# A change to a kernel

A Trainium2 kernel in raw Bass. Each change is traced through the code before it is run; then its result is given, and at the end why.

## The inputs

From the reference program:

~~~python
D_MODEL = 1024
BATCH = 1
SEQ = 512
DEPTH = 2
DEC_BATCH = 8
DEC_SEQ = 4
PAST_LEN = 256
PAGE_SIZE = 128
N_MIXERS = 2
N_ATTN_LAYERS = (DEPTH + 1) // 2
N_SSD_LAYERS = DEPTH // 2
DILATED_GROUPS = ((128, 1), (512, 4), (2048, 16))
ATTN_Q_HEADS = 16
ATTN_KV_HEADS = 4
HEAD_DIM = 128
ATTN_WIDTH = ATTN_Q_HEADS * HEAD_DIM
ATTN_KV_WIDTH = ATTN_KV_HEADS * HEAD_DIM
ATTN_SPLITS = [ATTN_WIDTH] * 3 + [ATTN_KV_WIDTH] * 3 + [ATTN_KV_WIDTH] * 3 + [ATTN_WIDTH]
ATTN_IN_DIM = sum(ATTN_SPLITS)
ROPE_THETA = 10000.0
SSD_D_INNER = 2 * D_MODEL
SSD_HEAD_DIM = 64
SSD_HEADS = SSD_D_INNER // SSD_HEAD_DIM
SSD_GROUPS = 4
SSD_HEADS_PER_GROUP = SSD_HEADS // SSD_GROUPS
SSD_STATE = 128
SSD_CONV = 4
SSD_CHUNK = 128
SSD_CONV_DIM = SSD_D_INNER + 2 * SSD_GROUPS * SSD_STATE
SSD_SPLITS = [SSD_D_INNER, SSD_CONV_DIM, SSD_HEADS]
SSD_IN_DIM = sum(SSD_SPLITS)
NORM_EPS = 1e-6
kernel_name = "hybrid_dilated_swa_mamba2_decoder_step"
_drawn_inputs = setup_inputs
def setup_inputs(seed: int = 0) -> dict:
    key = jax.random.key(seed)
    ks = jax.random.split(key, 20)
    f32 = jnp.float32
    def nrm(k, shape, scale):
        return scale * jax.random.normal(k, shape, f32)
    def kv_shape(win, batch, past):
        return (N_ATTN_LAYERS, batch, min(win, past), 2, ATTN_KV_HEADS, HEAD_DIM)
    dt0 = jnp.exp(jax.random.uniform(ks[15], (N_SSD_LAYERS, SSD_HEADS), f32,
                                     math.log(1e-3), math.log(1e-1)))
    return {
        "x_prompt": nrm(ks[0], (BATCH, SEQ, D_MODEL), 1.0),
        "x_sample": nrm(ks[1], (DEC_BATCH, DEC_SEQ, D_MODEL), 1.0),
        "cache_kv_w128": nrm(ks[2], kv_shape(DILATED_GROUPS[0][0], DEC_BATCH, PAST_LEN), 1.0),
        "cache_kv_w512": nrm(ks[3], kv_shape(DILATED_GROUPS[1][0], DEC_BATCH, PAST_LEN), 1.0),
        "cache_kv_w2048": nrm(ks[4], kv_shape(DILATED_GROUPS[2][0], DEC_BATCH, PAST_LEN), 1.0),
        "state_ssm": nrm(ks[5], (N_SSD_LAYERS, DEC_BATCH, SSD_HEADS, SSD_HEAD_DIM, SSD_STATE), 0.1),
        "state_conv": nrm(ks[6], (N_SSD_LAYERS, DEC_BATCH, SSD_CONV - 1, SSD_CONV_DIM), 1.0),
        "norm_pre": 1.0 + nrm(ks[7], (DEPTH, D_MODEL), 0.05),
        "norm_post": 1.0 + nrm(ks[8], (DEPTH, D_MODEL), 0.05),
        "attn_w_in": nrm(ks[9], (N_ATTN_LAYERS, D_MODEL, ATTN_IN_DIM), D_MODEL ** -0.5),
        "attn_w_out": nrm(ks[10], (N_ATTN_LAYERS, ATTN_WIDTH, D_MODEL), ATTN_WIDTH ** -0.5),
        "ssd_w_in": nrm(ks[11], (N_SSD_LAYERS, D_MODEL, SSD_IN_DIM), D_MODEL ** -0.5),
        "ssd_conv_w": nrm(ks[12], (N_SSD_LAYERS, SSD_CONV, SSD_CONV_DIM), SSD_CONV ** -0.5),
        "ssd_conv_b": nrm(ks[13], (N_SSD_LAYERS, SSD_CONV_DIM), 0.02),
        "ssd_dt_bias": dt0 + jnp.log(-jnp.expm1(-dt0)),
        "ssd_a_log": jnp.log(jax.random.uniform(ks[14], (N_SSD_LAYERS, SSD_HEADS), f32, 1.0, 16.0)),
        "ssd_d": 1.0 + nrm(ks[16], (N_SSD_LAYERS, SSD_HEADS), 0.1),
        "ssd_norm_w": 1.0 + nrm(ks[17], (N_SSD_LAYERS, SSD_D_INNER), 0.05),
        "ssd_w_out": nrm(ks[18], (N_SSD_LAYERS, SSD_D_INNER, D_MODEL), SSD_D_INNER ** -0.5),
    }
def setup_inputs(seed=0):
    import zlib
    import numpy as np
    out = dict(_drawn_inputs(seed))
    spreads = {}
    factors = {}
    for name, (base, spread) in spreads.items():
        noise = np.random.default_rng([zlib.crc32(name.encode()), seed]).standard_normal(out[name].shape)
        drawn = base * np.exp(spread * noise) if base else spread * noise
        out[name] = __import__('jax').numpy.asarray(drawn.astype(out[name].dtype))
    for name, factor in factors.items():
        out[name] = (out[name] * factor).astype(out[name].dtype)
    return out
~~~

## The kernel

This version passes the check below. Parts that the changes do not touch are left out, as marked.

~~~python
from contextlib import ExitStack
import numpy as np
import concourse.bass as bass
from concourse import mybir
F32 = mybir.dt.float32
F32R = mybir.dt.float32r
ALU = mybir.AluOpType
ACT = mybir.ActivationFunctionType
AX = mybir.AxisListType.X
P = 128
D = 1024
KD = D // P
SEQ = 512
NB, NT = 8, 4
NS = NB * NT
TOK = SEQ + NS
HALF = TOK // 2
TT = SEQ // P + 1
ROWS = [P] * (TT - 1) + [NS]
PAST = 256
HD = 128
# ... lines 22 to 33 left out
    def sb(self, name, shape, dt=F32):
        return self.ctx.enter_context(self.nc.sbuf_tensor(f"{self.tag}_{name}", shape, dt))
# ... lines 36 to 78 left out
def norm_phase(nc, tag, xt, ident, ident_dram, uhi, ulo, pre, src, ring, w_dram, w_at):
    w, whi, wlo = ring
    with ExitStack() as ctx:
# ... lines 82 to 109 left out
        def _(pool):
            for r in range(PAIR):
# ... lines 112 to 114 left out
                pool.tensor_tensor(wlo[:, r], w[:, r], whi[:, r].bitcast(F32), ALU.subtract).then_inc(parted, 1)
# ... lines 116 to 127 left out
        def _(act):
            for step in range(TT + 2):
# ... lines 130 to 140 left out
                if step >= 2:
                    i, r = step - 2, ROWS[step - 2]
                    act.wait_ge(turned_ready, i + 1)
                    act.activation(uhi[:, :, span[i]].rearrange("p (a k) c -> p a k c", a=2),
                                   turned[:, i % 2, :, 0:4 * r].rearrange("p a (k c) -> p a k c", k=4),
                                   ACT.Copy).then_inc(hi_ready, 1)
        @block.vector
        def _(dve):
            for step in range(TT + 2):
# ... lines 150 to 165 left out
                if step >= 2:
                    i, r = step - 2, ROWS[step - 2]
                    dve.wait_ge(hi_ready, i + 1)
                    dve.tensor_tensor(ulo[:, :, span[i]].rearrange("p (a k) c -> p a k c", a=2),
                                      turned[:, i % 2, :, 0:4 * r].rearrange("p a (k c) -> p a k c", k=4),
                                      uhi[:, :, span[i]].bitcast(F32).rearrange("p (a k) c -> p a k c", a=2),
                                      ALU.subtract).then_inc(lo_ready, 1)
def mix_phase(nc, tag, w_out, y_dram, xt, x_src, ident, post, dst, pre=None, uhi=None, ulo=None):
    with ExitStack() as ctx:
# ... lines 175 to 301 left out
        def _(act):
            def evacuate(o, r):
# ... lines 304 to 306 left out
                act.activation(two(fm[:, r]), halves(acc[:, r]), ACT.Copy).then_inc(fm_ready, 1)
# ... lines 308 to 315 left out
            for k in range(KI):
                if k % CK == 0:
                    act.wait_ge(part_in[k // CK], 16)
                    at = slice(k * P, (k + CK) * P)
                    act.activation(whi[:, 0, at], w[:, 0, at], ACT.Copy).then_inc(whi_ready, 1)
                act.wait_ge(y_in[k % YS], 16 * (k // YS) + 16)
                act.activation(yhi[:, k, :], y[:, k % YS], ACT.Copy).then_inc(yhi_ready, 1)
            act.wait_ge(w_in[1], 16)
            act.activation(whi[:, 1], w[:, 1], ACT.Copy).then_inc(whi_ready, 1)
# ... lines 325 to 327 left out
            act.activation(whi[:, 0], w[:, 0], ACT.Copy).then_inc(whi_ready, 1)
            act.wait_ge(cleared, 1)
            with act.Fori(0, KD // 2 - 2) as i:
                for o, r in ((2 * i + 1, 1), (2 * i + 2, 0)):
                    evacuate(o, r)
                    act.wait_ge(w_in[r], 16 * (i + 2))
                    act.activation(whi[:, r], w[:, r], ACT.Copy).then_inc(whi_ready, 1)
                    square_rows(o - 1, 1 - r)
            for o in range(KD - 3, KD):
                evacuate(o, o % 2)
                if o == KD - 3:
                    act.wait_ge(w_in[1], 16 * (KD // 2))
                    act.activation(whi[:, 1], w[:, 1], ACT.Copy).then_inc(whi_ready, 1)
# ... lines 341 to 344 left out
            for step in range(TT + 3 if pre is not None else 0):
# ... lines 346 to 356 left out
                if step >= 3:
                    i, r = step - 3, ROWS[step - 3]
                    act.wait_ge(turned_ready, i + 1)
                    act.activation(uhi[:, :, span[i]].rearrange("p (a k) c -> p a k c", a=2),
                                   acc[:, i % 2, :, 0:4 * r].rearrange("p a (k c) -> p a k c", k=4),
                                   ACT.Copy).then_inc(hi_ready, 1)
        @block.vector
        def _(dve):
# ... lines 365 to 369 left out
            def w_low(n, r, at=slice(0, KI * P)):
                dve.wait_ge(whi_ready, n)
                dve.tensor_tensor(wlo[:, r, at], w[:, r, at], whi[:, r, at].bitcast(F32), ALU.subtract) \
# ... lines 373 to 375 left out
            for k in range(KI):
# ... lines 377 to 379 left out
                dve.tensor_tensor(ylo[:, k, :], y[:, k % YS], yhi[:, k, :].bitcast(F32), ALU.subtract).then_inc(ylo_ready, 1)
# ... lines 381 to 413 left out
            for step in range(TT + 3 if pre is not None else TT):
# ... lines 415 to 434 left out
                if step >= 3:
                    i, r = step - 3, ROWS[step - 3]
                    dve.wait_ge(hi_ready, i + 1)
                    dve.tensor_tensor(ulo[:, :, span[i]].rearrange("p (a k) c -> p a k c", a=2),
                                      acc[:, i % 2, :, 0:4 * r].rearrange("p a (k c) -> p a k c", k=4),
                                      uhi[:, :, span[i]].bitcast(F32).rearrange("p (a k) c -> p a k c", a=2),
                                      ALU.subtract).then_inc(lo_ready, 1)
# ... lines 442 to 509 left out
def attention_phase(nc, uhi, ulo, ident, ring, w_in_dram, tables, caches, y_dram, p_kv, s_kv):
    w, whi, wlo = ring
    plan = ATTN
    with ExitStack() as ctx:
# ... lines 514 to 829 left out
        def _(act):
            def w_high(g, t):
                act.wait_ge(w_in[t % PAIR], TILES // PAIR * 16 * g + 16 * (t // PAIR))
                act.activation(whi[:, t % PAIR], w[:, t % PAIR], ACT.Copy).then_inc(whi_ready, 1)
# ... lines 834 to 844 left out
            def copied(st, item, dst, src, signal, value):
                filled(act, st, item)
                act.activation(dst, src, ACT.Copy).then_inc(signal, 1)
# ... lines 848 to 850 left out
            def projected(g, t):
# ... lines 852 to 855 left out
                if what[0] == "V":
# ... lines 857 to 860 left out
                    for h, (a, z) in enumerate(((0, HALF), (HALF, SEQ))):
                        act.activation(order[:, a // d:z // d, :],
                                       proj[:, t % PAIR, h, 0:z - a].rearrange("p (m r) -> p m r", r=d), ACT.Copy)
                    act.activation(v[:, SEQ:TOK], proj[:, t % PAIR, 1, SEQ - HALF:HALF], ACT.Copy).then_inc(v_ready, 1)
                    act.wait_ge(v_ready, NW * g + what[1] + 1)
                    act.sem_inc(proj_free[t % PAIR], 1)
                if what[0] == "G":
                    if what[1] == 0:
                        act.wait_ge(y_stored, 16 * g)
                    act.activation(two(yg[:, what[1], :]), halves(proj[:, t % PAIR]), ACT.Copy).then_inc(gates_ready, 1)
                    act.wait_ge(gates_ready, NH * g + what[1] + 1)
                    act.sem_inc(proj_free[t % PAIR], 1)
            def stage(st):
                for t in range(TILES):
# ... lines 875 to 878 left out
                    for item, g in st.items(t):
# ... lines 880 to 912 left out
                        elif item[0] == "PC":
# ... lines 914 to 917 left out
                            act.activation(cached_t[:, 0:3, :], b[:, 0:3 * P].rearrange("p (c q) -> p c q", c=3), ACT.Copy)
                            act.activation(cached_t[0:64, 3, :], b[0:64, 3 * P:4 * P], ACT.Copy).then_inc(s_turned, 1)
# ... lines 920 to 941 left out
        def _(dve):
# ... lines 943 to 1015 left out
            def merge_windows(g):
# ... lines 1017 to 1025 left out
                then(dve.tensor_tensor(row_top[:, :, :], row_top[:, :, :], wide, ALU.subtract), 3)
# ... lines 1027 to 1100 left out
        def _(pool):
            def w_low(g, t):
                r = t % PAIR
                pool.wait_ge(whi_ready, TILES * g + t + 1)
                pool.tensor_tensor(wlo[:, r], w[:, r], whi[:, r].bitcast(F32), ALU.subtract).then_inc(wlo_ready, 1)
# ... lines 1106 to 1139 left out
HG = 8
PD = 64
GW = HG * PD
ST = 128
TAPS = 4
PRE = TAPS - 1
WIDE = SEQ + PRE + NB * (NT + PRE)
COMP = WIDE - PRE
PAR = NB * PRE + TAPS + 1
TAIL = PRE + NB * PRE
B_AT, C_AT, X_AT = 0, 5, (1, 2, 3, 4)
RUNS = ((B_AT, 1), (X_AT[0], 4), (C_AT, 1))
def ssd_columns(t, e):
    if t == B_AT:
        return 2 * INNER + e * ST
    if t == C_AT:
        return 2 * INNER + NG * ST + e * ST
    if t < XBC:
        return INNER + e * GW + X_AT.index(t) * P
    return e * GW + (t - XBC) * P
def channel(t, e):
    return ssd_columns(t, e) - INNER
SSD_AHEAD = {
    -1: [("PAR",)],
    6: [("BT",), ("AC",), ("AT",), ("AS",), ("X", 0), ("BS",), ("X", 1)],
    7: [("CB",), ("CS",), ("HT", 0), ("DEC",), ("HT", 1), ("X", 2), ("BA", 0)],
    8: [("BB", 0), ("HT", 2), ("YD", 0), ("HT", 3), ("ST", 0), ("HT", 4), ("HT", 5), ("TB",), ("BA", 1), ("BB", 1),
        ("YO", 1)],
    9: [("HT", 6), ("ST", 1), ("HT", 7), ("YD", 1), ("TX",), ("X", 3), ("X", 4), ("OQ",), ("BA", 2), ("BB", 2)],
}
SSD_BEHIND = {
    0: [("YO", 2), ("ST", 2), ("YD", 2), ("BA", 3), ("BB", 3), ("BA", 4), ("BB", 4), ("YO", 3)],
    1: [("ST", 3), ("YD", 3), ("YO", 4), ("YD", 4)],
    2: [("FS",), ("Z", 0), ("HN", 0), ("Z", 1), ("HN", 1)],
# ... lines 1174 to 1181 left out
def ssd_phase(nc, uhi, ulo, ident, w_in_dram, tables, params, states, y_dram, p_out, s_out_dram):
# ... lines 1183 to 1186 left out
    with ExitStack() as ctx:
# ... lines 1188 to 1192 left out
        own = m.sb("own", [NS, NB])
        pick_f = m.sb("pick_f", [HG, HG * P])
        pick = m.sb("pick", [HG, HG * P], F32R)
        spread = m.sb("spread", [HG, 4, P])
        zero = m.sb("zero", [P, 1])
        rows = m.sb("rows", [P, 3, NG * HG])
        a_neg = m.sb("a_neg", [P, NG * HG])
        w = m.sb("w", [P, PAIR, KD * P])
        whi = m.sb("whi", [P, PAIR, KD * P], F32R)
        wlo = m.sb("wlo", [P, PAIR, KD * P], F32R)
        wd = m.sb("wd", [P, KD, NG * HG])
        wdhi = m.sb("wdhi", [P, KD, NG * HG], F32R)
        wdlo = m.sb("wdlo", [P, KD, NG * HG], F32R)
        dt_f = m.sb("dt_f", [NG * HG, TOK])
        dt = m.sb("dt", [P, TT, NG * HG])
        dta = m.sb("dta", [P, TT, NG * HG])
        sp_a = m.sb("sp_a", [P, TT, NG * HG])
        sp_b = m.sb("sp_b", [P, TT, NG * HG])
        sp_c = m.sb("sp_c", [P, TT, NG * HG])
        dt_e = m.sb("dt_e", [P, TT, HG])
        dta_e = m.sb("dta_e", [P, TT, HG])
        d_e = m.sb("d_e", [P, HG])
        acs = m.sb("acs", [P, TT, HG])
        acs_exp = m.sb("acs_exp", [P, TT, HG])
        acs_f = m.sb("acs_f", [HG, TOK])
        acs_hi = m.sb("acs_hi", [HG, TOK], F32R)
        acs_lo = m.sb("acs_lo", [HG, TOK], F32R)
        last_exp = m.sb("last_exp", [HG, NB])
        decay_rows = m.sb("decay_rows", [P, 4, NB])
        par_rows = m.sb("par_rows", [PAR, XBC * P])
        par = m.sb("par", [P, XBC, PAR])
        raw = m.sb("raw", [P, WIDE])
        conv = m.sb("conv", [P, 2, WIDE])
        tails = m.sb("tails", [P, XBC, TAIL])
        tail_rows = m.sb("tail_rows", [TAIL, XBC * P])
        xbc = m.sb("xbc", [P, XBC, TOK])
# ... lines 1229 to 1234 stand in the diff
        x_dt = m.sb("x_dt", [P, 2, GW])
        x_end = m.sb("x_end", [P, 2, GW])
        x_d = m.sb("x_d", [P, 2, GW])
        decay = m.sb("decay", [P, 2, HG, P])
        to_end = m.sb("to_end", [P, 2, HG])
        chunk_decay = m.sb("chunk_decay", [P, 2, HG])
        state = m.sb("state", [P, GW])
        state_rows = m.sb("state_rows", [P, 4, ST])
        h0 = m.sb("h0", [P, 4, NB, ST])
        h0_t = m.sb("h0_t", [P, 2, 4 * P])
        off_t = m.sb("off_t", [P, 4 * NS])
        y = m.sb("y", [P, TT, GW])
        square = m.sb("square", [P, GW])
        stats = m.sb("stats", [P, 3, TT])
        proj = m.ps("proj", [P, PAIR, 2, 512])
        small = [m.ps(f"small{b}", [P, 512]) for b in range(BANKS)]
        held = m.ps("held", [P, 512])
        s = m.sem
        held_back = s("held_back")
        wd_in, consts_in, w_in, = s("wd_in"), s("consts_in"), [s(f"w_in{r}") for r in range(PAIR)]
        whi_ready, wlo_ready, proj_ready = s("whi_ready"), s("wlo_ready"), s("proj_ready")
        proj_free = [s(f"proj_free{r}") for r in range(PAIR)]
        small_ready = [s(f"small_ready{b}") for b in range(BANKS)]
        small_free = [s(f"small_free{b}") for b in range(BANKS)]
        setup = s("setup")
        setup_act = s("setup_act")
        setup_pe = s("setup_pe")
        pick_ready = s("pick_ready")
        par_in, h0_in, norm_in = s("par_in"), s("h0_in"), s("norm_in")
        slices_ready = s("slices_ready")
        par_ready, acs_ready, acs_exp_ready = s("par_ready"), s("acs_ready"), s("acs_exp_ready")
        acs_f_ready, acs_hi_ready, acs_lo_ready = s("acs_f_ready"), s("acs_hi_ready"), s("acs_lo_ready")
# ... lines 1267 to 1272 stand in the diff
        seg_ready, decay_ready, chunk_decay_ready = s("seg_ready"), s("decay_ready"), s("chunk_decay_ready")
        to_end_ready, weights_ready = s("to_end_ready"), s("weights_ready")
        state_step, state_ready = s("state_step"), s("state_ready")
        y_step, y_ready = s("y_step"), s("y_ready")
        tails_ready, tails_stored = s("tails_ready"), s("tails_stored")
        final_ready, final_stored = s("final_ready"), s("final_stored")
        h0_scaled, h0_new, h0_stored = s("h0_scaled"), s("h0_new"), s("h0_stored")
        z_silu, gated, squares, mean_ready, inv_ready, rstd_ready = \
            s("z_silu"), s("gated"), s("squares"), s("mean_ready"), s("inv_ready"), s("rstd_ready")
        normed, out_ready, y_stored = s("normed"), s("out_ready"), s("y_stored")
        block = ctx.enter_context(nc.Block())
        span = [slice(c * P, c * P + ROWS[c]) for c in range(TT)]
        def bank(st, item):
            return small[st.place(item)[0]]
        def filled(eng, st, item):
            b, ahead = st.place(item)
            eng.wait_ge(small_ready[b], ahead + 1)
        def hold(eng):
            eng.sem_inc(held_back, 1)
        def free(eng, st, item):
            eng.sem_inc(small_free[st.place(item)[0]], 1)
        def heads(ap):
            return ap.rearrange("p (h d) -> p h d", h=HG)
        def per_head(ap):
            return ap.unsqueeze(2).broadcast_to([ap.shape[0], HG, PD])
        @block.sync
        def _(sp):
            def load_w(e, t, slot):
                src = w_in_dram.rearrange("(k p) n -> p k n", p=P)[:, :, bass.ds(ssd_columns(t, e), P)]
                sp.dma_start(w[:, slot].rearrange("p (k n) -> p k n", k=KD), src).then_inc(w_in[slot], 16)
            consts = ((tri[:, :], tables["tri"]), (tri_s[:, :], tables["tri_s"]), (mask[:, :], tables["mask"]),
                      (mask_s[:, :], tables["mask_ss"]), (own[:, :], tables["own"]), (pick_f[:, :], tables["pick"]),
                      (spread[:, :, :], tables["spread"]))
            assert len(consts) == SSD_CONSTS
            def stage(st):
                e, g = st.head, st.tail
                for t in range(GT):
                    if t == 0 and e is not None:
                        sp.wait_ge(par_ready, e)
                        for k, n in RUNS:
                            lo, hi, at = k * P, (k + n) * P, bass.ds(channel(k, e), n * P)
                            past = state_conv[0].rearrange("n k c -> (n k) c")[:, at]
                            sp.dma_start(par_rows[0:NB * PRE, lo:hi], past).then_inc(par_in, 16)
                            sp.dma_start(par_rows[NB * PRE:NB * PRE + TAPS, lo:hi], conv_w[0][:, at]).then_inc(par_in, 16)
                            sp.dma_start(par_rows[NB * PRE + TAPS:PAR, lo:hi], conv_b[:, at]).then_inc(par_in, 16)
# ... lines 1318 to 1325 left out
                    if t == 4 and g is not None:
                        sp.wait_ge(final_ready, g + 1)
                        sp.dma_start(p_ssm[0, 0].rearrange("h p s -> (h p) s")[bass.ds(GW * g, GW)]
                                     .rearrange("(j q) s -> q j s", q=P), state_rows[:, :, :]).then_inc(final_stored, 16)
                        for j in range(4):
                            sp.wait_ge(h0_new, 8 * g + 2 * j + 2)
                            sp.dma_start(s_ssm[0].rearrange("n h p s -> (h p) n s")[bass.ds(GW * g + P * j, P)], h0[:, j]) \
# ... lines 1333 to 1335 left out
                    if t == 4 and e is not None:
                        sp.wait_ge(normed, TT * e)
                        sp.dma_start(norm_row[:, :], norm_w[0, bass.ds(GW * e, GW)].partition_broadcast(P)) \
                            .then_inc(norm_in, 16)
                        sp.wait_ge(h0_stored, 16 * 4 * e)
                        for j in range(4):
                            src = state_ssm[0].rearrange("n h p s -> (h p) n s")[bass.ds(GW * e + P * j, P)]
# ... lines 1343 to 1353 left out
            dt_in = ((wd[:, :, :], w_in_dram.rearrange("(k p) n -> p k n", p=P)[:, :, 2 * INNER + 2 * NG * ST:]),
# ... lines 1355 to 1369 left out
        def _(pe):
# ... lines 1371 to 1386 left out
            def item_(st, e, item):
# ... lines 1388 to 1410 left out
                elif what == "BT":
                    pe.wait_ge(xbc_ready, XBC * e + B_AT + 1)
                    for i in range(TT - 1):
                        last = turn(b[:, i * ST:(i + 1) * ST], xbc[:, B_AT, span[i]], ident[:, :])
                elif what == "BS":
                    last = turn(b[0:NS, 0:ST], xbc[:, B_AT, span[TT - 1]], ident[:, :])
# ... lines 1417 to 1421 left out
                elif what == "CS":
# ... lines 1423 to 1425 left out
                elif what == "DEC":
                    pe.wait_ge(last_exp_ready, e + 1)
                    for j in range(4):
                        last = pe.matmul(b[:, j * NB:(j + 1) * NB], spread[:, j, :], last_exp[:, :],
# ... lines 1430 to 1445 left out
                        last = turn(b[0:ROWS[c], j * P:(j + 1) * P], xbc[:, X_AT[j], span[c]], ident[:, :])
                elif what in ("BA", "BB"):
                    pe.wait_ge(acs_lo_ready, e + 1)
                    pe.wait_ge(pick_ready, 1)
                    r = ROWS[c]
                    for i in range(4):
                        h = i + (4 if what == "BB" else 0)
                        pe.matmul(b[0:P, i * r:(i + 1) * r], pick[:, h * P:(h + 1) * P], acs_hi[:, span[c]],
                                  start=True, stop=False)
                        last = pe.matmul(b[0:P, i * r:(i + 1) * r], pick[:, h * P:(h + 1) * P], acs_lo[:, span[c]],
                                         start=False, stop=True)
                elif what == "ST":
                    pe.wait_ge(x_end_ready, TT * e + c + 1)
                    pe.wait_ge(b_rows_ready, 2 * e + 1)
                    last = pe.matmul(b[:, :], b_rows[:, c, :], x_end[:, c % 2, :], start=True, stop=True)
                elif what == "YD":
                    pe.wait_ge(weights_ready, TT * e + c + 1)
                    pe.wait_ge(x_dt_ready, TT * e + c + 1)
                    r = ROWS[c]
                    if r < P:
                        hold(pe)
                    for h in range(HG):
                        last = pe.matmul(b[0:r, h * PD:(h + 1) * PD], decay[0:r, c % 2, h, 0:r],
                                         x_dt[0:r, c % 2, h * PD:(h + 1) * PD], start=True, stop=True)
                elif what == "YO":
                    if c < TT - 1:
                        pe.wait_ge(state_ready, 4 * e + c)
                        last = pe.matmul(b[:, :], xbc[:, C_AT, span[c]], state[:, :], start=True, stop=True)
                    else:
                        pe.wait_ge(off_t_ready, e + 1)
                        for j in range(4):
                            last = turn(b[0:NS, j * P:(j + 1) * P], off_t[:, j * NS:(j + 1) * NS], ident[:, :])
                elif what == "FS":
                    pe.wait_ge(state_ready, 4 * e + 4)
# ... lines 1480 to 1490 stand in the diff
                    for j in range(4):
                        last = turn(b[0:ROWS[c], j * P:(j + 1) * P], z[:, j, span[c]], ident[:, :])
                elif what == "YT":
                    pe.wait_ge(normed, TT * e + c + 1)
                    r = ROWS[c]
                    if r < P:
                        hold(pe)
                    for j in range(4):
                        last = turn(b[:, j * r:(j + 1) * r], y[0:r, c, j * P:(j + 1) * P], ident[0:r, 0:r])
                last.then_inc(small_ready[n], 1)
            def from_old(e, i):
                pe.wait_ge(h0_t_ready, 8 * e + i + 1)
                if i == 0:
                    pe.wait_ge(off_t_ready, e)
                for n in range(4):
                    seq = 4 * (i % 2) + n
                    at = (i // 2) * NS + NT * seq
                    last = pe.matmul(held[:, at:at + NT], h0_t[:, i % 2, n * P:(n + 1) * P],
                                     xbc[:, C_AT, SEQ + NT * seq:SEQ + NT * seq + NT], start=True, stop=True)
                last.then_inc(off_done, 1)
            def all_dt():
                pe.wait_ge(setup, 2)
                for kk in range(KD):
                    for a, b in ((wdhi, uhi), (wdhi, ulo), (wdlo, uhi)):
                        for h in range(2):
                            last = pe.matmul(small[1 + h][0:NG * HG, 0:HALF], a[:, kk, :], b[:, kk, h * HALF:(h + 1) * HALF],
                                             start=(kk == 0 and a is wdhi and b is uhi),
                                             stop=(kk == KD - 1 and a is wdlo))
                last.then_inc(setup_pe, 1)
            def turn_dt():
                pe.wait_ge(setup_act, 2)
                for c in range(TT):
                    last = turn(held[0:ROWS[c], c * NG * HG:(c + 1) * NG * HG], dt_f[:, span[c]],
                                ident[0:NG * HG, 0:NG * HG])
# ... lines 1525 to 1550 left out
        def _(act):
            def w_high(e, t):
                act.wait_ge(w_in[t % PAIR], GT // PAIR * 16 * e + 16 * (t // PAIR) + 16)
                act.activation(whi[:, t % PAIR], w[:, t % PAIR], ACT.Copy).then_inc(whi_ready, 1)
            def copied(st, item, dst, src, signal, value):
                filled(act, st, item)
                act.activation(dst, src, ACT.Copy).then_inc(signal, 1)
                act.wait_ge(signal, value)
                free(act, st, item)
            def raw_out(e, t):
# ... lines 1561 to 1563 left out
                act.activation(raw[:, PRE:PRE + HALF], x[:, 0, 0:HALF], ACT.Copy)
                act.activation(raw[:, PRE + HALF:PRE + SEQ], x[:, 1, 0:SEQ - HALF], ACT.Copy)
                new = raw[:, PRE + SEQ:WIDE].rearrange("p (n k) -> p n k", n=NB)[:, :, PRE:PRE + NT]
                act.activation(new, x[:, 1, SEQ - HALF:HALF].rearrange("p (n k) -> p n k", n=NB), ACT.Copy) \
# ... lines 1568 to 1570 left out
            def first_tap(e, t):
                act.wait_ge(past_ready, XBC * e + t + 1)
                act.activation(conv[:, 0, 0:COMP], raw[:, 0:COMP], ACT.Identity, scale=par[:, t, NB * PRE:NB * PRE + 1],
                               bias=par[:, t, PAR - 1:PAR]).then_inc(tap0_ready, 1)
            def silu(e, t):
                act.wait_ge(conv_ready, 3 * (XBC * e + t) + 3)
                act.activation(xbc[:, t, 0:SEQ], conv[:, 1, 0:SEQ], ACT.Silu)
                runs = conv[:, 1, SEQ + PRE:WIDE].rearrange("p (n k) -> p n k", n=NB)
                act.activation(xbc[:, t, SEQ:TOK].rearrange("p (n k) -> p n k", n=NB), runs[:, :, 0:NT], ACT.Silu) \
                    .then_inc(xbc_ready, 1)
            def all_dt():
                act.wait_ge(setup_pe, 1)
                for h in range(2):
                    last = act.activation(dt_f[:, h * HALF:(h + 1) * HALF], small[1 + h][0:NG * HG, 0:HALF], ACT.Copy)
                last.then_inc(setup_act, 1)
            def soften():
# ... lines 1587 to 1590 left out
                act.activation(pick[:, :], pick_f[:, :], ACT.Copy).then_inc(pick_ready, 1)
            for t in range(PAIR):
                w_high(0, t)
            act.wait_ge(wd_in, 16 * 4)
            act.activation(wdhi[:, :, :], wd[:, :, :], ACT.Copy).then_inc(setup_act, 1)
            def run(st, items):
                for item, e in items:
                    what = item[0]
                    c = item[1] if len(item) > 1 else None
                    b = bank(st, item) if what != "OQ" else None
                    if what == "PAR":
                        copied(st, item, par[:, :, :].rearrange("p t k -> p (t k)"), b[:, 0:XBC * PAR], par_ready, e + 1)
                    elif what == "AC":
                        filled(act, st, item)
                        act.wait_ge(y_ready, TT * e)
                        act.activation(acs[:, 0:TT - 1, :].rearrange("p c h -> p (c h)"), b[:, 0:(TT - 1) * HG], ACT.Copy)
                        act.activation(acs[0:NS, TT - 1, :], b[0:NS, (TT - 1) * HG:TT * HG], ACT.Copy)
                        act.activation(acs_exp[:, 0:TT - 1, :].rearrange("p c h -> p (c h)"), b[:, 0:(TT - 1) * HG], ACT.Exp)
                        act.activation(acs_exp[0:NS, TT - 1, :], b[0:NS, (TT - 1) * HG:TT * HG], ACT.Exp) \
                            .then_inc(acs_ready, 1)
                        act.wait_ge(acs_ready, e + 1)
                        free(act, st, item)
                    elif what == "AT":
                        act.wait_ge(acs_lo_ready, e)
                        copied(st, item, acs_f[:, 0:SEQ], b[0:HG, :], acs_f_ready, 2 * e + 1)
                    elif what == "AS":
                        filled(act, st, item)
                        act.activation(last_exp[:, :], b[0:HG, 0:NS].rearrange("p (n t) -> p n t", t=NT)[:, :, NT - 1],
                                       ACT.Exp).then_inc(last_exp_ready, 1)
                        copied(st, item, acs_f[:, SEQ:TOK], b[0:HG, 0:NS], acs_f_ready, 2 * e + 2)
                        act.activation(acs_hi[:, :], acs_f[:, :], ACT.Copy).then_inc(acs_hi_ready, 1)
                    elif what == "BT":
                        copied(st, item, b_rows[:, 0:TT - 1, :].rearrange("p c s -> p (c s)"), b[:, :], b_rows_ready, 2 * e + 1)
                    elif what == "BS":
# ... lines 1625 to 1630 stand in the diff
                        act.wait_ge(h0_scaled, 8 * e)
                        copied(st, item, decay_rows[:, :, :].rearrange("p j n -> p (j n)"), b[:, 0:4 * NB],
                               decay_rows_ready, e + 1)
                    elif what == "TB":
                        act.wait_ge(tails_stored, 16 * 2 * len(RUNS) * e)
                        copied(st, item, tail_rows[:, 0:4 * P], b[0:TAIL, :], tails_ready, 2 * e + 1)
                    elif what == "TX":
                        copied(st, item, tail_rows[:, 4 * P:], b[0:TAIL, 0:2 * P], tails_ready, 2 * e + 2)
                    elif what == "X":
                        act.wait_ge(x_d_ready, TT * e)
                        copied(st, item, x_rows[0:ROWS[c], c, :], b[0:ROWS[c], :], x_rows_ready, TT * e + c + 1)
                    elif what == "BB":
                        r = ROWS[c]
                        act.wait_ge(seg_ready, TT * e + c + 1)
                        if c < TT - 1:
                            for i, it in enumerate((("BA", c), ("BB", c))):
                                last = act.activation(chunk_decay[:, c % 2, 4 * i:4 * i + 4],
                                                      bank(st, it)[:, :].rearrange("p (h i) -> p h i", h=4)[:, :, P - 1],
                                                      ACT.Exp)
                            last.then_inc(chunk_decay_ready, 1)
                        act.activation(decay[0:r, c % 2, :, 0:r], decay[0:r, c % 2, :, 0:r], ACT.Exp) \
                            .then_inc(decay_ready, 1)
                    elif what == "OQ":
                        act.wait_ge(off_done, 8 * e + 8)
                        act.activation(off_t[:, :], held[:, 0:4 * NS], ACT.Copy).then_inc(off_t_ready, 1)
                    elif what == "FS":
                        act.wait_ge(final_stored, 16 * e)
                        copied(st, item, state_rows[:, :, :].rearrange("p j s -> p (j s)"), b[:, :], final_ready, e + 1)
                    elif what == "Z":
                        r = ROWS[c]
                        act.wait_ge(gated, TT * e + c + 1)
                        act.wait_ge(squares, TT * e + c)
                        act.activation(square[0:r, :], y[0:r, c, :], ACT.Square, accum_out=stats[0:r, 0, c:c + 1]) \
                            .then_inc(squares, 1)
# ... lines 1665 to 1671 left out
            def stage(st):
                h = st.head
                for t in range(-1, GT):
                    if t >= 0 and h is not None:
# ... lines 1676 to 1689 left out
                        else:
                            if t == XBC:
                                act.wait_ge(y_stored, 16 * h)
                            act.activation(two(z[:, t - XBC, :]), halves(proj[:, t % PAIR]), ACT.Copy).then_inc(z_ready, 1)
# ... lines 1694 to 1704 left out
        def _(dve):
# ... lines 1706 to 1713 left out
            then(dve.tensor_tensor(wdlo[:, :, :], wd[:, :, :], wdhi[:, :, :].bitcast(F32), ALU.subtract))
# ... lines 1715 to 1733 left out
                then(dve.tensor_scalar(poly, c_, 1.0 / 19, 1.0 / 17, ALU.mult, ALU.add))
                for k in (15, 13, 11, 9, 7, 5, 3, 1):
                    then(dve.tensor_tensor(poly, poly, c_, ALU.mult))
                    then(dve.tensor_scalar(poly, poly, 1.0 / k, None, ALU.add))
                then(dve.tensor_tensor(poly, poly, b_, ALU.mult))
                then(dve.scalar_tensor_tensor(out=poly, in0=poly, scalar=2.0, in1=a_, op0=ALU.mult, op1=ALU.add))
                dve.wait_ge(setup_act, 3)
                then(dve.tensor_scalar(a_neg[:, :], a_neg[:, :], -1.0, None, ALU.mult))
                then(dve.tensor_tensor(dta[:, :, :], poly, a_neg[:, :].unsqueeze(1).broadcast_to([P, TT, n]), ALU.mult))
                then(dve.memset(stats[:, :, :], 1.0))
            def taps(e, t):
                dve.wait_ge(tap0_ready, XBC * e + t + 1)
                dve.wait_ge(xbc_ready, XBC * e + t)
                at = 3 * (XBC * e + t)
                for k in range(1, TAPS):
                    dve.scalar_tensor_tensor(out=conv[:, k % 2, 0:COMP], in0=raw[:, k:k + COMP],
                                             scalar=par[:, t, NB * PRE + k:NB * PRE + k + 1],
                                             in1=conv[:, (k - 1) % 2, 0:COMP], op0=ALU.mult, op1=ALU.add) \
                        .then_inc(conv_ready, 1)
                    dve.wait_ge(conv_ready, at + k)
                dve.wait_ge(tail_ready, 2 * (XBC * e + t) + 2)
                dve.sem_inc(raw_free, 1)
            def run(st, items):
                for item, e in items:
                    what = item[0]
                    c = item[1] if len(item) > 1 else None
                    b = bank(st, item) if what != "OQ" else None
                    if what == "AS":
                        dve.wait_ge(acs_hi_ready, e + 1)
                        dve.tensor_tensor(acs_lo[:, :], acs_f[:, :], acs_hi[:, :].bitcast(F32), ALU.subtract) \
                            .then_inc(acs_lo_ready, 1)
                    elif what == "BS":
                        dve.wait_ge(b_rows_ready, 2 * e + 2)
                        dve.wait_ge(consts_in, 16 * SSD_CONSTS)
# ... lines 1768 to 1774 stand in the diff
                        dve.wait_ge(acs_ready, e + 1)
                        for i in range(4):
                            h = i + (4 if what == "BB" else 0)
                            last = dve.scalar_tensor_tensor(
                                out=decay[0:r, c % 2, h, 0:r], in0=b[0:r, i * r:(i + 1) * r],
                                scalar=acs[0:r, c, h:h + 1], in1=(mask if c < TT - 1 else mask_s)[0:r, 0:r],
                                op0=ALU.subtract, op1=ALU.add)
                        if what == "BB":
                            last.then_inc(seg_ready, 1)
                            dve.wait_ge(seg_ready, TT * e + c + 1)
                            if c < TT - 1:
                                dve.wait_ge(chunk_decay_ready, 4 * e + c + 1)
                            free(dve, st, ("BA", c))
                            free(dve, st, ("BB", c))
                            dve.wait_ge(decay_ready, TT * e + c + 1)
                            if c < TT - 1:
                                dve.tensor_copy(to_end[:, c % 2, :], decay[:, c % 2, :, P - 1]) \
                                    .then_inc(to_end_ready, 1)
                            else:
                                dve.tensor_reduce(to_end[0:NS, c % 2, :],
                                                  decay[0:NS, c % 2, :, NT - 1:NS:NT], AX, ALU.add) \
                                    .then_inc(to_end_ready, 1)
                            dve.wait_ge(to_end_ready, TT * e + c + 1)
                            dve.wait_ge(cb_ready, 2 * e + (1 if c < TT - 1 else 2))
                            dve.tensor_tensor(decay[0:r, c % 2, :, 0:r], decay[0:r, c % 2, :, 0:r],
                                              cb[0:r, c, 0:r].unsqueeze(1).broadcast_to([r, HG, r]), ALU.mult) \
                                .then_inc(weights_ready, 1)
                    elif what == "ST":
                        filled(dve, st, item)
                        if c == 0:
                            dve.tensor_copy(state[:, :], b[:, :]).then_inc(state_ready, 1)
                        else:
                            dve.wait_ge(chunk_decay_ready, 4 * e + c + 1)
                            dve.tensor_tensor(heads(state[:, :]), heads(state[:, :]),
# ... lines 1809 to 1820 left out
                    elif what == "YD":
# ... lines 1822 to 1842 left out
                    elif what == "HN":
                        j, half = c // 2, c % 2
                        filled(dve, st, item)
                        dve.wait_ge(h0_scaled, 8 * e + c + 1)
                        x = h0[:, j, 4 * half:4 * half + 4, :].rearrange("p n s -> p (n s)")
# ... lines 1848 to 1850 left out
                    elif what == "Z":
# ... lines 1852 to 1857 left out
                        if c == TT - 1:
                            dve.wait_ge(squares, TT * (e + 1))
                            dve.tensor_scalar(stats[:, 1, :], stats[:, 0, :], 1.0 / GW, EPS, ALU.mult, ALU.add) \
# ... lines 1861 to 1881 left out
                    if 0 <= t < XBC and st.head is not None:
                        taps(st.head, t)
                    if st.tail is None and t == 1:
                        soften()
                    run(st, st.rest(t))
            all_groups(dve, SSD, stage)
        @block.gpsimd
        def _(pool):
            def w_low(e, t):
                r = t % PAIR
                pool.wait_ge(whi_ready, GT * e + t + 1)
                pool.tensor_tensor(wlo[:, r], w[:, r], whi[:, r].bitcast(F32), ALU.subtract).then_inc(wlo_ready, 1)
            for t in range(PAIR):
                w_low(0, t)
            pool.wait_ge(setup, 1)
            def run(st, items):
                for item, e in items:
                    if item[0] == "BA":
                        c = item[1]
                        r = ROWS[c]
                        pool.wait_ge(x_rows_ready, TT * e + c + 1)
                        pool.wait_ge(slices_ready, 3 * e + 3)
                        pool.wait_ge(y_ready, TT * e + max(c - 1, 0))
                        pool.tensor_tensor(heads(x_dt[0:r, c % 2, :]), heads(x_rows[0:r, c, :]), per_head(dt_e[0:r, c, :]),
                                           ALU.mult).then_inc(x_dt_ready, 1)
                        pool.tensor_tensor(heads(x_d[0:r, c % 2, :]), heads(x_rows[0:r, c, :]), per_head(d_e[0:r, :]),
                                           ALU.mult).then_inc(x_d_ready, 1)
                    elif item[0] == "BB":
                        c = item[1]
                        r = ROWS[c]
                        pool.wait_ge(x_dt_ready, TT * e + c + 1)
                        pool.wait_ge(to_end_ready, TT * e + c + 1)
                        if c >= 2:
                            pool.wait_ge(state_ready, 4 * e + c - 1)
                        pool.tensor_tensor(heads(x_end[0:r, c % 2, :]), heads(x_dt[0:r, c % 2, :]),
                                           per_head(to_end[0:r, c % 2, :]), ALU.mult).then_inc(x_end_ready, 1)
                    elif item[0] == "HN":
                        c = item[1]
                        j, half = c // 2, c % 2
                        if c == 0:
                            pool.wait_ge(decay_rows_ready, e + 1)
                            pool.wait_ge(h0_t_ready, 8 * e + 8)
                        x = h0[:, j, 4 * half:4 * half + 4, :]
                        pool.tensor_tensor(x, x, decay_rows[:, j, 4 * half:4 * half + 4].unsqueeze(2)
                                           .broadcast_to([P, 4, ST]), ALU.mult).then_inc(h0_scaled, 1)
            def stage(st):
                h = st.head
                for t in range(-1, GT):
                    if 0 <= t < XBC and h is not None:
                        pool.wait_ge(raw_ready, XBC * h + t + 1)
                        if t == 0:
                            pool.wait_ge(par_ready, h + 1)
                        hold(pool)
                        runs = raw[:, PRE + SEQ:WIDE].rearrange("p (n k) -> p n k", n=NB)
                        pool.tensor_copy(runs[:, :, 0:PRE], par[:, t, 0:NB * PRE].rearrange("p (n k) -> p n k", n=NB)) \
                            .then_inc(past_ready, 1)
                    if t >= 0 and h is not None:
                        nxt = t + PAIR
                        w_low(h + nxt // GT, nxt % GT)
                    if 0 <= t < XBC and h is not None:
                        if t == 0:
                            pool.wait_ge(tails_ready, 2 * h)
                            hold(pool)
                        pool.tensor_copy(tails[:, t, 0:PRE], raw[:, SEQ:SEQ + PRE]).then_inc(tail_ready, 1)
                        pool.tensor_copy(tails[:, t, PRE:TAIL].rearrange("p (n k) -> p n k", n=NB), runs[:, :, NT:NT + PRE]) \
                            .then_inc(tail_ready, 1)
                    run(st, st.items(t))
            all_groups(pool, SSD, stage)
def build(nc, x, t, out, scratch):
    y_dram, h_dram, hs_dram = scratch
    pre, post = x["norm_pre"], x["norm_post"]
    ssd_params = (x["ssd_conv_w"], x["ssd_conv_b"], x["ssd_dt_bias"][0], x["ssd_a_log"][0], x["ssd_d"][0], x["ssd_norm_w"])
# ... lines 1954 to 1978 left out
def tables():
    half = HD // 2
    inv = (np.float32(10000.0) ** (-np.arange(half, dtype=np.float32) / np.float32(half))).astype(np.float32)
    pos = np.concatenate([np.arange(SEQ), np.tile(PAST + np.arange(NT), NB)]).astype(np.float32)
# ... lines 1983 to 2000 left out
    return {
# ... lines 2002 to 2007 left out
        "own": ones(si // NT == np.arange(NB)[None, :]),
# ... lines 2009 to 2014 left out
_OUTS = {
    "y_prompt": (1, SEQ, D), "y_sample": (NB, NT, D),
    "p_kv_w128": (1, 1, 128, 2, NG, HD), "p_kv_w512": (1, 1, SEQ, 2, NG, HD), "p_kv_w2048": (1, 1, SEQ, 2, NG, HD),
    "p_ssm": (1, 1, NG * HG, PD, ST), "p_conv": (1, 1, PRE, INNER + 2 * NG * ST),
    "s_kv_w128": (1, NB, 128, 2, NG, HD), "s_kv_w512": (1, NB, PAST + NT, 2, NG, HD),
    "s_kv_w2048": (1, NB, PAST + NT, 2, NG, HD),
    "s_ssm": (1, NB, NG * HG, PD, ST), "s_conv": (1, NB, PRE, INNER + 2 * NG * ST),
# ... lines 2022 to 2038 left out
~~~

## The check

Each version is built for the chip and then run in the instruction-level simulator with its race detector on. The run must end, and the outputs must be finite and agree with the reference within bounds. A version can fail by a data race, a semaphore race, a deadlock, NaN or inf, wrong values, a read of memory that it has not written, or a refusal by the build. The simulator fills memory that was never written with NaN and refuses most reads of bytes that still belong to an earlier tile. The race detector takes semaphore waits and drains, with what follows from them, as order. Queue order serves between TensorE's matmuls and transposes, except in the row-tile case below; on another engine it does not order a compute instruction's write after an earlier compute instruction's read, whatever the distance. It also counts as data races, when nothing orders them, two engines on one PSUM bank and 32-partition quadrant, reads included; two matmuls from different row tiles of one tiling mode into one bank and quadrant; and two Pool instructions in which different Q7 cores both read or both write the same 16 partitions, the cores being counted from each operand's start partition. A wait on an engine's compute instruction covers its earlier compute instructions. Most reads of SBUF or PSUM bytes last written under another tensor's name are refused, padding included.

## Change 1, to the kernel above

~~~diff
--- before.py
+++ after.py
@@ -1229,6 +1229,8 @@
         z = m.sb("z", [P, 4, TOK])
         b_rows = m.sb("b_rows", [P, TT, ST])
         b_own = m.sb("b_own", [NS, NB, ST])
+        b_parts = m.sb("b_parts", [3 * NS, NB * ST], F32R)
+        x_parts = m.sb("x_parts", [3 * NS, GW], F32R)
         cb = m.sb("cb", [P, TT, P])
         norm_row = m.sb("norm_row", [P, GW])
         x_rows = m.sb("x_rows", [P, TT, GW])
@@ -1267,6 +1269,7 @@
         last_exp_ready, decay_rows_ready = s("last_exp_ready"), s("decay_rows_ready")
         raw_ready, past_ready, tail_ready, raw_free = s("raw_ready"), s("past_ready"), s("tail_ready"), s("raw_free")
         tap0_ready, conv_ready, xbc_ready, z_ready = s("tap0_ready"), s("conv_ready"), s("xbc_ready"), s("z_ready")
+        b_hi_ready, b_lo_ready, x_hi_ready, x_lo_ready = s("b_hi_ready"), s("b_lo_ready"), s("x_hi_ready"), s("x_lo_ready")
         b_rows_ready, b_own_ready, cb_ready = s("b_rows_ready"), s("b_own_ready"), s("cb_ready")
         h0_t_ready, off_done, off_t_ready = s("h0_t_ready"), s("off_done"), s("off_t_ready")
         x_rows_ready, x_dt_ready, x_d_ready, x_end_ready = s("x_rows_ready"), s("x_dt_ready"), s("x_d_ready"), s("x_end_ready")
@@ -1480,11 +1483,10 @@
                     for j in range(4):
                         last = turn(b[:, j * P:(j + 1) * P], state[:, j * P:(j + 1) * P], ident[:, :])
                 elif what == "HN":
-                    pe.wait_ge(x_end_ready, TT * e + TT)
-                    pe.wait_ge(b_own_ready, e + 1)
+                    pe.wait_ge(x_lo_ready, e + 1)
+                    pe.wait_ge(b_lo_ready, e + 1)
                     j, half = c // 2, c % 2
-                    last = pe.matmul(b[:, :], x_end[0:NS, 0, j * P:(j + 1) * P],
-                                     b_own[:, 4 * half:4 * half + 4, :].rearrange("p n s -> p (n s)"),
+                    last = pe.matmul(b[:, :], x_parts[:, j * P:(j + 1) * P], b_parts[:, half * 512:(half + 1) * 512],
                                      start=True, stop=True)
                 elif what == "Z":
                     pe.wait_ge(z_silu, e + 1)
@@ -1625,6 +1627,15 @@
                         copied(st, item, b_rows[0:NS, TT - 1, :], b[0:NS, 0:ST], b_rows_ready, 2 * e + 2)
                     elif what == "CB":
                         copied(st, item, cb[:, 0:TT - 1, :].rearrange("p c i -> p (c i)"), b[:, :], cb_ready, 2 * e + 1)
+                        own_rows = b_own[:, :, :].rearrange("p n s -> p (n s)")
+                        act.wait_ge(b_own_ready, e + 1)
+                        act.activation(b_parts[0:NS, :], own_rows, ACT.Copy).then_inc(b_hi_ready, 1)
+                        act.activation(b_parts[2 * NS:3 * NS, :], own_rows, ACT.Copy).then_inc(b_hi_ready, 1)
+                    elif what == "YD":
+                        if c == TT - 1:
+                            act.wait_ge(x_end_ready, TT * e + TT)
+                            act.activation(x_parts[0:NS, :], x_end[0:NS, 0, :], ACT.Copy).then_inc(x_hi_ready, 1)
+                            act.activation(x_parts[NS:2 * NS, :], x_end[0:NS, 0, :], ACT.Copy).then_inc(x_hi_ready, 1)
                     elif what == "CS":
                         copied(st, item, cb[0:NS, TT - 1, 0:NS], b[0:NS, 0:NS], cb_ready, 2 * e + 2)
                     elif what == "DEC":
@@ -1768,7 +1779,15 @@
                         dve.tensor_tensor(b_own[:, :, :], b_rows[0:NS, TT - 1, :].unsqueeze(1).broadcast_to([NS, NB, ST]),
                                           own[:, :].unsqueeze(2).broadcast_to([NS, NB, ST]), ALU.mult) \
                             .then_inc(b_own_ready, 1)
+                    elif what == "FS":
+                        dve.wait_ge(x_hi_ready, 2 * e + 2)
+                        dve.tensor_tensor(x_parts[2 * NS:3 * NS, :], x_end[0:NS, 0, :], x_parts[0:NS, :].bitcast(F32),
+                                          ALU.subtract).then_inc(x_lo_ready, 1)
                     elif what in ("BA", "BB"):
+                        if what == "BA" and c == 0:
+                            dve.wait_ge(b_hi_ready, 2 * e + 2)
+                            dve.tensor_tensor(b_parts[NS:2 * NS, :], b_own[:, :, :].rearrange("p n s -> p (n s)"),
+                                              b_parts[0:NS, :].bitcast(F32), ALU.subtract).then_inc(b_lo_ready, 1)
                         r = ROWS[c]
                         filled(dve, st, item)
                         dve.wait_ge(consts_in, 16 * SSD_CONSTS)
~~~

### Trace

1. The diff, hunk by hunk.
   - Allocation adds `b_parts` [96, 1024] F32R (4096 B per partition) and `x_parts` [96, 512] F32R (2048 B).
   - Four semaphores are added: `b_hi_ready`, `b_lo_ready`, `x_hi_ready`, `x_lo_ready`.
   - PE `HN` replaces the fp32 matmul of `x_end` and `b_own` (K=32) by one over `x_parts` and `b_parts` (K=96), with new waits.
   - ACT `CB` gains a wait on `b_own_ready` and two copies into `b_parts` rows 0:32 and 64:96. A new ACT `YD` branch for c=4 fills `x_parts` rows 0:32 and 32:64.
   - DVE gains an `FS` branch (`x_parts` rows 64:96) and a step before `BA` 0 (`b_parts` rows 32:64).

2. Is the product right? `x_parts` holds hi, hi, lo. `b_parts` holds hi, lo, hi. The 96-row contraction gives xhi·bhi + xhi·blo + xlo·bhi, so only lo·lo is lost. For half=1, `b_parts[:, 512:1024]` is n=4..7 of the flattened [8, 128], the same columns as the old `4 * half:4 * half + 4`. The output is [128, 512], one 2 KiB bank. The `j` slice is unchanged. The values agree.

3. Are the operands legal? The ACT copies read partition 0 and write 0, 32 or 64, each over 32 partitions. Both DVE subtracts read two SBUF inputs starting at partition 0, in one quadrant, so the Vector page's warning about inputs in different quadrants does not apply. Shapes are [32, 1024] and [32, 512] on both sides, and `.bitcast(F32)` keeps 4 bytes. Both matmul operands are F32R, and each is written as F32R by ACT Copy or DVE subtract. That is the pattern of `whi` and `wlo`, which use the same two engines' writes or Pool's. All 96 rows of both are written. No PSUM operand is added outside the old bank.

4. Does space hold? The growth is 6144 B. Summing the printed SSD tensors per partition:
   - `own` to `a_neg`: 32+4096+4096+2048+4+384+128 = 10788.
   - `w`, `whi`, `wlo`: 24576. `wd` and its parts: 3072. `dt_f`: 2176. `dt` to `sp_c`: 3200. `dt_e` to `acs_exp`: 672. The `acs_f` trio: 6528. `last_exp` and `decay_rows`: 160. Running total 51172.
   - `par_rows` 3072, `par` 696, `raw` 2284, `conv` 4568, `tails` 648, `tail_rows` 3072, `xbc` 13056, `z` 8704: running total 87272.
   - `b_rows` 2560, `b_own` 4096, the new pair 6144, `cb` 2560, `norm_row` 2048, `x_rows` 10240, `x_dt`/`x_end`/`x_d` 12288, `decay` 8192, two small ones 128: running total 135528.
   - `state` and `state_rows` 4096, `h0` 16384, `h0_t` 4096, `off_t` 512, `y` 10240, `square` 2048, `stats` 60: 172964.
   The four triangle and mask tensors have their shapes left out; two of 512 B and two of 128 B give 174244. `uhi` and `ulo` at 8×544×4 would add 34816, and `ident` 512: 209572. The Trainium skill's SBUF page gives about 208 KiB usable, which leaves about 3,200 B. The build's outer allocations are left out. `xt` at 20480 B could not have been live even before the change, since 203428 + 20480 passes about 208 KiB. The sum fits, with small padding, but is tight and remains the unseen risk.

5. Can ACT block for ever at `CB`? It waits `b_own_ready` ≥ e+1. DVE increments it at `BS`, in slot 6, after `b_rows_ready` ≥ 2e+2, which ACT raises at its own `BS` in slot 6. `CB` is the first item of slot 7. `copied` frees the bank before the new wait, so PE is not held by it. DVE items before `BS` (`AS`) need `acs_hi_ready`, also from ACT slot 6. For e=0: `b_rows_ready` 2, `b_own_ready` 1, then `b_hi_ready` 2. DVE waits that value at `BA` 0, the last item of slot 7, after ACT's `CB`. No cycle.

6. Can ACT block at `YD` 4? It waits `x_end_ready` ≥ 5e+5, raised by Pool at `BB` 4 in slot 0 of the tail. Pool needs `to_end_ready` 5e+5 from DVE `BB` 4, which needs `decay_ready` 5e+5 from ACT `BB` 4, also slot 0. `YD` 4 is last in slot 1, so ACT has already issued that. Pool's `w_low` in slot 0 asks for the `whi_ready` of tile 2. ACT's `w_high` calls inside `stage` are left out, but Pool's slot 0 can ask only for work of ACT's slot 0 if both keep the same pace. DVE before `BB` 4 runs `YO` 2, `ST` 2, `YD` 2, `BA` 3, `BB` 3, `BA` 4 and, where there is a head, `taps` of tile 0, none fed by ACT slot 1. It closes on the slot order.

7. Do DVE `FS` and PE `HN` connect? `FS` is first in slot 2. DVE waits `x_hi_ready` 2e+2, raised by ACT in slot 1 (e=0: 2; e=3: 8). PE `HN` 0 follows `FS` and `Z` 0 and waits `x_lo_ready` e+1 and `b_lo_ready` e+1. PE itself needs nothing of `HN` for `FS`, so DVE reaches `FS`. What `st.rest(t)` yields is left out.

8. Are reads ordered after writes? PE waits on the lo parts only. Each lo subtract ran after DVE waited both hi increments, so rows written by ACT follow transitively. DVE's read of `b_own`, its own earlier write, is covered: `b_own_ready` to ACT, `b_hi_ready` back to DVE. DVE's read of `x_end` follows Pool's write through ACT's `x_end_ready` wait and `x_hi_ready`. The x_end slot for c=4 is 4%2=0, as copied.

9. Are rewrites ordered after the old reads? For `b_own` at `BS` e+1, the readers are now ACT (DVE waited `b_hi_ready`) and DVE's own subtract. Queue order does not cover that second one, but PE waits `b_lo_ready` before `HN` 0, and DVE's `filled` for `HN` 0 in slot 2 waits PE, before slot 6. For `x_end` slot 0 at Pool `BB` 0 of e+1, the new readers are the ACT copies and the DVE subtract. Pool waits `to_end_ready` 5(e+1)+1, which DVE raises after its `HN` e waits, and those follow `x_lo_ready`.

10. Are `b_parts` and `x_parts` rewritten too early? ACT `CB` e+1 waits `b_own_ready` e+2. DVE raises that at `BS` e+1, after its `filled` waits for the `HN` items that precede slot 6. The slots of `HN` 2 to 7 are left out, but before the change PE read `b_own` in every `HN` and DVE overwrote it at that same `BS`, so those reads were ordered ahead of it. `x_parts` at `YD` 4 of e+1 comes later on ACT than that wait. DVE's rows follow through `b_hi_ready` and `x_hi_ready`.

11. Semaphores: each new one has a single incrementing engine and monotone targets. The K=96 matmul replaces a K=32 one, each bank still gets one start/stop group per `HN`, and `filled`/`free` are unchanged. Dropping PE's `x_end_ready` wait in `HN` loses nothing, since `x_lo_ready` implies it.

12. Weighing: no fault was found in values, ordering or slots. The riskiest new access is ACT's rewrite of `b_parts` in group e+1 against PE's `HN` reads of group e, closed by `act.wait_ge(b_own_ready, e + 1)` behind DVE's `HN` waits. The remaining doubt is the tight space sum, with the build's outer tensors left out. The forecast is a pass.

Verdict before the run: it passes the check (chance of passing: 80 in 100).

### Result

The version passed the check. It also gave the right result on a Trainium2 chip.

## Why change 1 passed

A near version failed with a data race:

~~~text
RaceCondition: Serialization hazard (Pool instruction with Q7 core 2 writing SBUF partitions 32-47 then Pool instruction with Q7 core 0 writing SBUF partitions 32-47): the earlier instruction is Pool instruction #259 and engine Pool is only synchronized with Pool instructions through #257 when the current instruction issues; two Q7 cores both reading, or both writing, the same 16 SBUF partitions at the same time can corrupt data and hang the Pool engine (seen on trn2 hardware). Make the Pool engine wait for the earlier instruction's completion before it issues the current one.
Earlier instruction:
[cut]
~~~

From that version to this one:

~~~diff
--- before.py
+++ after.py
@@ -1780,5 +1780,13 @@
                                           own[:, :].unsqueeze(2).broadcast_to([NS, NB, ST]), ALU.mult) \
                             .then_inc(b_own_ready, 1)
+                    elif what == "FS":
+                        dve.wait_ge(x_hi_ready, 2 * e + 2)
+                        dve.tensor_tensor(x_parts[2 * NS:3 * NS, :], x_end[0:NS, 0, :], x_parts[0:NS, :].bitcast(F32),
+                                          ALU.subtract).then_inc(x_lo_ready, 1)
                     elif what in ("BA", "BB"):
+                        if what == "BA" and c == 0:
+                            dve.wait_ge(b_hi_ready, 2 * e + 2)
+                            dve.tensor_tensor(b_parts[NS:2 * NS, :], b_own[:, :, :].rearrange("p n s -> p (n s)"),
+                                              b_parts[0:NS, :].bitcast(F32), ALU.subtract).then_inc(b_lo_ready, 1)
                         r = ROWS[c]
                         filled(dve, st, item)
@@ -1927,12 +1935,4 @@
                         pool.tensor_tensor(heads(x_end[0:r, c % 2, :]), heads(x_dt[0:r, c % 2, :]),
                                            per_head(to_end[0:r, c % 2, :]), ALU.mult).then_inc(x_end_ready, 1)
-                    elif item[0] == "CS":
-                        pool.wait_ge(b_hi_ready, 2 * e + 2)
-                        pool.tensor_tensor(b_parts[NS:2 * NS, :], b_own[:, :, :].rearrange("p n s -> p (n s)"),
-                                           b_parts[0:NS, :].bitcast(F32), ALU.subtract).then_inc(b_lo_ready, 1)
-                    elif item[0] == "YD" and item[1] == TT - 1:
-                        pool.wait_ge(x_hi_ready, 2 * e + 2)
-                        pool.tensor_tensor(x_parts[2 * NS:3 * NS, :], x_end[0:NS, 0, :], x_parts[0:NS, :].bitcast(F32),
-                                           ALU.subtract).then_inc(x_lo_ready, 1)
                     elif item[0] == "HN":
                         c = item[1]
~~~

The lo subtract into `b_parts[NS:2 * NS, :]` could break most easily, because its output starts at partition 32. In this version it runs on DVE (`dve.tensor_tensor(b_parts[NS:2 * NS, :], ...)`), and so does the `x_parts[2 * NS:3 * NS, :]` subtract at partition 64. Every printed Pool operand then starts at partition 0, so one Q7 core always serves the same 16 partitions.

The near version issued both subtracts from Pool. Cores are counted from the operand's start, so core 0 writes partitions 32-47 of `b_parts`. A Pool instruction starting at 0 uses core 2 there. The message reports exactly that pair: core 2, then core 0, on 32-47, with Pool synchronized only through #257 while the earlier one is #259. Output partitions 32-47 point to the `"CS"` subtract. The earlier one is likely the slot's `w_low` write of `wlo[:, r]`, since `b_hi_ready` comes from ACT and orders no recent Pool instruction. The rule comes from the message and the check's text.

The DVE lines remain ordered: `dve.wait_ge(b_hi_ready, 2 * e + 2)` precedes the read of ACT's rows, and PE waits `b_lo_ready` and `x_lo_ready` before `HN`.

The trace in hindsight. The forecast was right. Steps 7 to 9 decided it: the waits around `b_parts`, `x_parts`, `b_own` and `x_end` close as stated. Step 3 has both subtracts on DVE but never names the Pool core hazard that the choice of engine avoids.

The sums of step 4 recount to 172964, 209572 and about 3,200 left. Step 4 rested on left-out shapes (masks, `uhi`, `ulo`, `ident`), step 6 on the unprinted pace of `w_high`, step 7 on `st.rest`, and step 10 on the unprinted slots of `HN` 2 to 7 and on the old kernel's order. The pass settles the doubts about space and deadlock, and no race was reported in the simulated run.

To carry over. When an elementwise step that writes at a start partition other than 0 is placed on Pool, count the Q7 cores from that start and look for a wait on the preceding Pool instructions that touch the same 16 partitions. If the step sits on DVE or ACT instead, that core count does not arise. Check the semaphore chain from its sources, to its readers and back to its next rewrite, and on DVE check that two SBUF inputs start in the same quadrant.
